# A change to a kernel

A Trainium2 kernel in raw Bass. Each change is traced through the code before it is run; then its result is given, and at the end why.

## The inputs

From the reference program:

~~~python
D_MODEL = 1024
BATCH = 1
SEQ = 256
DEPTH = 2
EPS = 1e-6
GLA_HEADS = 4
GLA_DK = 128
GLA_DV = 256
GLA_GATE_RANK = 16
GLA_GATE_TAU = 16.0
GLA_CHUNK = 64
GLA_PROJ = GLA_HEADS * (2 * GLA_DK + 2 * GLA_DV) + GLA_GATE_RANK
SWA_HEADS = 16
SWA_KV_HEADS = 4
SWA_GROUP = SWA_HEADS // SWA_KV_HEADS
SWA_HEAD_DIM = 64
SWA_WINDOW = 128
SWA_BLOCK = 128
ROT_DIM = SWA_HEAD_DIM // 4
ROPE_THETA = 500000.0
PEER_HEADS = 8
PEER_N_KEYS = 128
PEER_EXPERTS = PEER_N_KEYS * PEER_N_KEYS
PEER_TOPK = 16
PEER_QDIM = 256
PEER_BLOCK = 128
DEPTH_2 = 1
RET_HEADS = 4
RET_DK = 256
RET_DV = 256
RET_CHUNK = 128
MLA_HEADS = 8
MLA_NOPE = 128
MLA_ROPE = 64
MLA_V = 128
MLA_Q_LORA = 384
MLA_KV_LORA = 256
ATTN_BLOCK = 128
ROPE_THETA_2 = 10000.0
N_GROUPS = 4
EXPERTS_PER_GROUP = 8
TOP_K = 2
D_EXPERT = 256
RET_QK_W = RET_HEADS * RET_DK
RET_V_W = RET_HEADS * RET_DV
MLA_V_W = MLA_HEADS * MLA_V
IN_W = sum(SPLITS)
_drawn_inputs = setup_inputs
def setup_inputs(seed=0):
    out = dict(first_inputs(seed))
    for name, value in second_inputs(seed + 1).items():
        if name != "x":
            out[name + "_2"] = value
    return out
def setup_inputs(seed=0):
    import zlib
    import numpy as np
    out = dict(_drawn_inputs(seed))
    spreads = {}
    factors = {'norm_g': 3.077,
     'gla_b_g2': 3.75,
     'gla_norm_g': 5.56,
     'kv_mod_b': 4.792,
     'kv_norm_g': 8.0,
     'swa_sinks': 6.986,
     'norm1_2': 7.397,
     'norm2_2': 4.484,
     'q_norm_2': 8.0,
     'kv_norm_2': 8.0,
     'b_grp_2': 8.0,
     'b_exp_2': 6.089,
     'final_norm_2': 2.844}
    for name, (base, spread) in spreads.items():
        noise = np.random.default_rng([zlib.crc32(name.encode()), seed]).standard_normal(out[name].shape)
        drawn = base * np.exp(spread * noise) if base else spread * noise
        out[name] = __import__('jax').numpy.asarray(drawn.astype(out[name].dtype))
    for name, factor in factors.items():
        out[name] = (out[name] * factor).astype(out[name].dtype)
    return out
~~~

## The kernel

This version passes the check below. Parts that the changes do not touch are left out, as marked.

~~~python
from contextlib import ExitStack
import numpy as np
import concourse.bass as bass
from concourse import mybir
F32 = mybir.dt.float32
F32R = mybir.dt.float32r
I32 = mybir.dt.int32
U32 = mybir.dt.uint32
ALU = mybir.AluOpType
ACT = mybir.ActivationFunctionType
AX = mybir.AxisListType
P = 128
D = 1024
T = 256
DC = D // P
TT = T // P
# ... lines 17 to 25 left out
NG, EG = 4, 8
NE = NG * EG
NEG = -1.0e30
LOW = -3.0e38
RING = 4
HALVES = 4
CH = 1024
STREAM = [
# ... lines 34 to 52 left out
def offsets(table):
    at, out = 0, {}
# ... lines 55 to 63 left out
SO, _ = offsets(STREAM)
# ... lines 65 to 123 left out
def block_program(nc, stream, vecs, xin, pos, wg2, subk, consts, consts_g, consts_s, consts2, out):
    ctx = ExitStack()
    with ctx:
        def sb(name, shape, dt=F32):
            return ctx.enter_context(nc.sbuf_tensor(name, shape, dt))
        ring = [sb(f"ring{i}", [P, CH]) for i in range(RING)]
        xT = sb("xT", [P, DC, T])
        hT = sb("hT", [P, DC, T])
# ... lines 132 to 142 left out
        h_parts = sb("h_parts", [P, 2, DC, T], F32R)
        w_parts = [sb(f"w_parts{i}", [P, 2, CH // 2], F32R) for i in range(HALVES)]
        a_parts = sb("a_parts", [P, 2, 2, T], F32R)
# ... lines 146 to 149 left out
        bank = [ctx.enter_context(nc.psum_tensor(f"bank{i}", [P, 512], F32)) for i in range(8)]
# ... lines 151 to 165 left out
        def sem(name):
            if name not in sems:
                sems[name] = ctx.enter_context(nc.semaphore(name))
            return sems[name]
# ... lines 170 to 180 left out
        landed = [sem(f"landed{i}") for i in range(RING)]
        ring_free = sem("ring_free")
# ... lines 183 to 200 left out
        def _(sp):
            rounds = N_SLOTS // RING
            with sp.Fori(0, rounds) as r:
                for s in range(RING):
                    sp.wait_ge(ring_free, r * RING + (s + 1))
                    sp.dma_start(ring[s][:, :], stream[r * RING + s]).then_inc(landed[s], 16)
            for s in range(N_SLOTS - rounds * RING):
                sp.wait_ge(ring_free, rounds * RING + s + 1)
                sp.dma_start(ring[s][:, :], stream[rounds * RING + s]).then_inc(landed[s], 16)
# ... lines 210 to 225 left out
        def project(pe, name, k, src, tile, n=DC):
# ... lines 227 to 230 left out
            for q in range(n):
                mm = pe.matmul(t[:, 0:T], w[:, q * P:(q + 1) * P], src[:, q, :], start=(q == 0), stop=(q == n - 1))
                if q == 0:
                    mm.then_inc(ring_free, 1)
            mm.then_inc(full_sem(tile), 1)
        def project_tokens(pe, name, src, tile, halves):
            for nh in range(halves):
# ... lines 238 to 242 left out
                for kp in range(4):
                    w = slot(name, nh * 4 + kp)
                    pe.wait_ge(landed_sem(name, nh * 4 + kp), landed_at(name, nh * 4 + kp))
                    for q in range(2):
                        for a in range(TT):
# ... lines 248 to 250 left out
                            if q == 0 and a == 0:
                                mm.then_inc(ring_free, 1)
# ... lines 253 to 256 left out
        def mod_pe(pe):
            pe.sem_inc(ring_free, RING - 1)
            for b in range(4):
                pe.sem_inc(free[b], 1)
            t = open_tile("mod")
            pe.wait_ge(free_sem("mod"), freed("mod") - 1)
            with pe.Fori(0, 40 // RING) as it:
                for s in range(RING):
                    pe.wait_ge(sem("mod_part"), it * RING + (s + 1))
                    column(pe, t[:, bass.ds(it * RING + s, 1)], hT[:, s, 0:P]).then_inc(ring_free, 1)
            column(pe, t[:, 511:512], hT[:, RING - 1, 0:P]).then_inc(full_sem("mod"), 1)
# ... lines 268 to 331 left out
        def peer_pe(pe, l):
# ... lines 333 to 337 left out
            for a in range(TT):
                for h in range(PH):
# ... lines 340 to 344 left out
                    for half in range(2):
                        mm = pe.matmul(t[:, half * NK:(half + 1) * NK], R.q[:, 2 * h + half, a * P:(a + 1) * P],
                                       R.subk[:, half, :], start=True, stop=True)
                    mm.then_inc(full_sem(f"{n}_s{a}{h}"), 1)
            pe.sem_inc(sem(f"{n}_half_free"), HALVES)
# ... lines 350 to 362 left out
            pe.sem_inc(sem(f"{n}_hot_free"), 8)
            pe.sem_inc(sem(f"{n}_table_free"), 2)
            with pe.Fori(0, T // 8) as it:
                for s in range(8):
# ... lines 367 to 369 left out
                    pe.matmul(bank[4 + s // 4][:, (s % 4) * P:(s % 4 + 1) * P], hot[:, s, 0, :], hot[:, s, 1, :],
# ... lines 371 to 376 left out
        def up_pe(pe, l, first, last):
            n, base = f"p{l}", SO[f"peer{l}_u"][0]
            with pe.Fori(first // 4, last // 4) as it:
                for k in range(4):
                    for j in range(2):
                        half = 2 * k + j
                        pe.wait_ge(sem(f"{n}_low"), it * 8 + (half + 1))
                        w = w_parts[half % HALVES]
                        for q in range(4):
                            ws = slice(q * P, (q + 1) * P)
                            for i, (wp, hp) in enumerate(((0, 0), (0, 1), (1, 0))):
                                mm = pe.matmul(bank[k][:, 0:T], w[:, wp, ws], h_parts[:, hp, 4 * j + q, :],
                                               start=(j == 0 and q == 0 and i == 0),
                                               stop=(j == 1 and q == 3 and i == 2))
                                if j == 0 and q == 0 and i == 0:
                                    mm.then_inc(ring_free, 1)
                        mm.then_inc(sem(f"{n}_half_free"), 1)
        def down_pe(pe, l):
            n = f"p{l}"
            for b in range(4, 8):
                pe.matmul(bank[b][:, 0:384], C("cols")[0:1, 5:6].broadcast_to([1, P]), cst[0:1, 0:384],
                          start=True, stop=False, skip_group_check=True)
                pe.matmul(bank[b][:, 384:512], C("cols")[0:1, 5:6].broadcast_to([1, P]), cst[0:1, 0:P],
                          start=False, stop=False, skip_group_check=True)
            with pe.Fori(0, NK // 8) as it:
                for k in range(8):
                    for e in range(2):
                        half = 2 * k + e
                        pe.wait_ge(sem(f"{n}_low"), it * 16 + (2 * NK + half + 1))
                        if e == 0:
                            pe.wait_ge(sem(f"{n}_gated"), it * 8 + (k + 1))
                        w = w_parts[half % HALVES]
                        for a in range(TT):
                            for i, (ap, wp) in enumerate(((0, 0), (0, 1), (1, 0))):
                                mm = pe.matmul(bank[4 + 2 * a + e][:, :], a_parts[:, k % 2, ap, a * P:(a + 1) * P],
                                               w[:, wp, :], start=False, stop=False, skip_group_check=True)
                                if e == 0 and a == 0 and i == 0:
                                    mm.then_inc(ring_free, 1)
                        mm.then_inc(sem(f"{n}_half_free"), 1)
                    if k % 2:
                        m = k // 2
                        pe.wait_ge(sem(f"{n}_part"), it * 4 + (m + 1))
                        column(pe, bank[0][:, bass.ds(it * 4 + m, 1)], hT[:, 4 + m % 2, 0:P]).then_inc(ring_free, 1)
            column(pe, bank[0][:, 511:512], hT[:, 5, 0:P]).then_inc(sem(f"{n}_sum"), 1)
        def back_pe(pe, n):
            pe.wait_ge(sem(f"{n}_ysb"), 4)
            for c in range(DC):
# ... lines 424 to 449 left out
        def swa_pe(pe):
# ... lines 451 to 462 left out
            for c in range(DC):
                project(pe, "swa_q", c, hT, f"w_q{c}")
            for c in range(DC):
# ... lines 466 to 469 left out
            def scores(h, t):
                c, rows = h // 2, slice((h % 2) * SHD, (h % 2 + 1) * SHD)
# ... lines 472 to 478 left out
            attention_pe(pe, "w", SH, scores, lambda h: slice((h // 4) * P, (h // 4 + 1) * P), S.v)
            pe.wait_ge(free_sem("w_o14"), freed("w_o14"))
            pe.wait_ge(free_sem("w_o15"), freed("w_o15"))
            for c in range(DC):
                project(pe, "swa_out", c, A.o, f"w_out{c}")
        def mix_pe(pe):
# ... lines 485 to 501 left out
            for h in range(RH):
                t = open_tile(f"r_s{h}")
                pe.wait_ge(free_sem(f"r_s{h}"), freed(f"r_s{h}") - 1)
                for jb, cols, qs in ((0, slice(0, T), slice(0, T)), (1, slice(T, T + P), slice(P, T))):
# ... lines 506 to 509 left out
            for h in range(RH):
# ... lines 511 to 513 left out
                for e in range(2):
                    vs = slice(h * 256 + e * P, h * 256 + (e + 1) * P)
# ... lines 516 to 537 left out
            for c in range(DC):
                project(pe, "ret_o", c, M.y, f"r_o{c}")
            pe.wait_ge(sem("m_cqn"), 3)
            for k in range(6):
                w = slot("mla_uq", k)
                pe.wait_ge(landed_sem("mla_uq", k), landed_at("mla_uq", k))
                for j in range(2):
# ... lines 545 to 547 left out
                    for q in range(3):
                        mm = pe.matmul(t[:, 0:T], w[:, (3 * j + q) * P:(3 * j + q + 1) * P], M.cq[:, q, :],
                                       start=(q == 0), stop=(q == 2))
                        if j == 0 and q == 0:
                            mm.then_inc(ring_free, 1)
                    mm.then_inc(full_sem(f"m_q{i}"), 1)
            pe.wait_ge(sem("m_ckvn"), 2)
            for k in range(2):
                w = slot("mla_uk", k)
                pe.wait_ge(landed_sem("mla_uk", k), landed_at("mla_uk", k))
                for j in range(4):
                    t = open_tile(f"m_k{4 * k + j}")
                    pe.wait_ge(free_sem(f"m_k{4 * k + j}"), freed(f"m_k{4 * k + j}") - 1)
                    for q in range(2):
                        mm = pe.matmul(t[:, 0:T], w[:, (2 * j + q) * P:(2 * j + q + 1) * P], M.ckv[:, q, :],
                                       start=(q == 0), stop=(q == 1))
                        if j == 0 and q == 0:
                            mm.then_inc(ring_free, 1)
                    mm.then_inc(full_sem(f"m_k{4 * k + j}"), 1)
            for nh in range(2):
                w = slot("mla_uv", nh)
                pe.wait_ge(landed_sem("mla_uv", nh), landed_at("mla_uv", nh))
                for a in range(TT):
                    t = open_tile(f"m_v{nh}{a}")
                    pe.wait_ge(free_sem(f"m_v{nh}{a}"), freed(f"m_v{nh}{a}") - 1)
                    for q in range(2):
                        mm = pe.matmul(t[:, :], M.ckv[:, q, a * P:(a + 1) * P], w[:, q * 512:(q + 1) * 512],
                                       start=(q == 0), stop=(q == 1))
                        if a == 0 and q == 0:
                            mm.then_inc(ring_free, 1)
# ... lines 578 to 583 left out
            def scores(h, t):
# ... lines 585 to 587 left out
                for o, qs, n in ((0, slice(0, P), P), (P, slice(P, T), T)):
# ... lines 589 to 591 left out
            attention_pe(pe, "m", MH, scores, lambda h: slice(h * P, (h + 1) * P), M.vm)
            pe.wait_ge(free_sem("m_o7"), freed("m_o7"))
            pe.wait_ge(free_sem("m_o6"), freed("m_o6"))
            for c in range(DC):
                project(pe, "mla_o", c, A.o, f"m_out{c}")
            pe.wait_ge(sem("merged"), 1)
            for c in range(DC):
                project(pe, "mix_out", c, M.mg, f"mix{c}")
        def moe_pe(pe):
# ... lines 601 to 608 left out
            for a in range(TT):
                for q in range(DC):
                    mm = pe.matmul(t[a][:, 0:NG + NE], hT[:, q, a * P:(a + 1) * P], w[:, q * P:q * P + NG + NE],
                                   start=(q == 0), stop=(q == DC - 1))
                    if a == 0 and q == 0:
                        mm.then_inc(ring_free, 1)
# ... lines 615 to 618 left out
            for a in range(TT):
                mm = pe.transpose(t[0:NE, a * P:(a + 1) * P], E.gate[:, a, :], ident)
            mm.then_inc(full_sem("e_gt"), 1)
            pe.wait_ge(free_sem("e_gt"), freed("e_gt"))
            for e in range(NE // 2):
                t = open_tile(f"e_b{e}")
                pe.wait_ge(free_sem(f"e_b{e}"), freed(f"e_b{e}") - 1)
                for k in range(2):
                    mm = pe.matmul(t[:, k * T:(k + 1) * T], cst[0:NE, 2 * e + k:2 * e + k + 1].broadcast_to([NE, P]),
                                   E.gt[0:NE, :], start=True, stop=True)
# ... lines 629 to 676 stand in the diff
        G, R, A, S, M, E, B, G2 = (Bag() for _ in range(8))
        G2.r2 = None
        ph = Place()
        G.gl = ph(T)
        G.wg2 = ph(4 * P)
        G.cst = ph(NCG)
        G.q = ph(GH * T).rearrange("p (h t) -> p h t", h=GH)
# ... lines 684 to 725 left out
        mark = ph.at
        S.k = ph(4 * T).rearrange("p (c t) -> p c t", c=4)
        S.v = ph(TT * 512).rearrange("p (a n) -> p a n", a=2)
        S.q = ph(8 * T).rearrange("p (c t) -> p c t", c=8)
        S.tmp = ph(T)
        S.cst = ph(NCS)
        S.mask, S.perm = S.cst[:, 0:384], S.cst[:, 384:384 + P]
# ... lines 733 to 756 left out
        E.l = ph(TT * (NG + NE)).rearrange("p (a n) -> p a n", a=2)
        E.g8 = ph(TT * 8).rearrange("p (a n) -> p a n", a=2)
        E.m8 = ph(TT * 8).rearrange("p (a n) -> p a n", a=2)
        E.i8 = ph(TT * 8).rearrange("p (a n) -> p a n", a=2)
        E.if8 = ph(TT * 8).rearrange("p (a n) -> p a n", a=2)
        E.oh = ph(TT * NG).rearrange("p (a n) -> p a n", a=2)
        E.x8 = ph(TT * 8).rearrange("p (a n) -> p a n", a=2)
        E.w = ph(TT * 8).rearrange("p (a n) -> p a n", a=2)
        E.tmp = ph(TT * NE).rearrange("p (a n) -> p a n", a=2)
        E.ew = ph(TT * 8).rearrange("p (a n) -> p a n", a=2)
        E.ew2 = ph(TT * 8).rearrange("p (a n) -> p a n", a=2)
        E.gate = ph(TT * NE).rearrange("p (a n) -> p a n", a=2)
        E.gt = ph(T)
        E.gb = ph(NE * T).rearrange("p (e t) -> p e t", e=NE)
        E.sa = ph(2 * 512).rearrange("p (s n) -> p s n", s=2)
        E.hp = ph(2 * 512).rearrange("p (s n) -> p s n", s=2)
        E.hid = ph(2 * 512).rearrange("p (s f t) -> p s f t", s=2, f=2)
# ... lines 774 to 799 left out
        def copy_act(act, dst, name, src=None, func=ACT.Copy):
# ... lines 801 to 814 left out
        def gla_act(act):
# ... lines 816 to 834 left out
            for h in range(GH):
# ... lines 836 to 838 left out
                act.activation(G.sq[:, h % 2, :, :], bank[4 + h][:, :].rearrange("p (e t) -> p e t", e=2),
# ... lines 840 to 842 left out
        def peer_act(act, l):
# ... lines 844 to 850 left out
            base = SO[f"peer{l}_u"][0]
            def high(i_k, count, landing, table):
                slot_ = (table + i_k) % RING
                act.wait_ge(landed[slot_], landing)
                for j in range(2):
                    half = 2 * i_k + j
                    act.wait_ge(sem(f"{n}_half_free"), count + (j + 1))
                    act.activation(w_parts[half % HALVES][:, 0, :], ring[slot_][:, j * 512:(j + 1) * 512],
                                   ACT.Copy).then_inc(sem(f"{n}_high"), 1)
            def gelu(i, k, count):
                act.wait_ge(sem(f"{n}_half_free"), HALVES + count)
                act.activation(W[:, i, :], bank[k][:, 0:T], ACT.Gelu).then_inc(sem(f"{n}_gelu"), 1)
            def tile_at(i):
                return 16 * ((base + i) // RING + 1)
            high(0, 0, tile_at(0), base)
            for part, (first, last) in enumerate(((0, ROUTE_TILE // 2), (ROUTE_TILE // 2, ROUTE_TILE), (ROUTE_TILE, NK - 4))):
# ... lines 867 to 872 left out
                with act.Fori(first // 4, last // 4) as it:
                    for k in range(4):
                        high((k + 1) % 4, it * 8 + 2 * (k + 1), it * 16 + tile_at(k + 1), base)
                        gelu(bass.ds(it * 4 + k, 1), k, it * 8 + 2 * (k + 1))
            for i in range(NK - 4, NK):
                if i + 1 < NK:
                    high((i + 1) % 4, 2 * (i + 1), tile_at(i + 1), base)
                gelu(slice(i, i + 1), i % 4, 2 * (i + 1))
            base = SO[f"peer{l}_v"][0]
            with act.Fori(0, NK // 8) as it:
                for k in range(8):
                    c = base + k + k // 2
                    act.wait_ge(landed[c % RING], it * 48 + 16 * (c // RING + 1))
                    for j in range(2):
                        half = 2 * k + j
                        act.wait_ge(sem(f"{n}_half_free"), it * 16 + (2 * NK + half + 1))
                        act.activation(w_parts[half % HALVES][:, 0, :], ring[c % RING][:, j * 512:(j + 1) * 512],
                                       ACT.Copy).then_inc(sem(f"{n}_high"), 1)
                    if k == 0:
                        act.wait_ge(sem(f"{n}_table_free"), 2 + T // 4)
                    act.activation(a_parts[:, k % 2, 0, :], W[:, bass.ds(it * 8 + k, 1), :].rearrange("p i t -> p (i t)"),
                                   ACT.Copy).then_inc(sem(f"{n}_ahigh"), 1)
            back_act(act, n)
        def back_act(act, n):
            act.wait_ge(sem(f"{n}_sum"), 1)
            for a in range(4):
                act.activation(B.y[:, a, :], bank[4 + a][:, :], ACT.Copy).then_inc(signal(f"{n}_ysb"), 1)
                act.wait_ge(sem(f"{n}_ysb"), signalled(f"{n}_ysb"))
        def attention_act(act, n, heads):
            for h in range(heads):
                for b, cols in ((0, slice(0, P)), (1, slice(P, 3 * P))):
# ... lines 904 to 912 left out
        def swa_act(act):
# ... lines 914 to 919 left out
            for c in range(DC):
# ... lines 921 to 926 left out
        def mix_act(act):
# ... lines 928 to 934 left out
            for c in range(8):
                copy_act(act, M.g[:, c, :], f"r_g{c}", func=ACT.Silu)
# ... lines 937 to 957 left out
            root_act(act, "ckv", G2.r2)
            for i in range(12):
                copy_act(act, M.qn[:, i, :] if i < 8 else M.qp[:, i - 8, :], f"m_q{i}")
            for i in range(8):
                copy_act(act, M.kn[:, i, :], f"m_k{i}")
            for nh in range(2):
                for a in range(TT):
# ... lines 965 to 970 stand in the diff
            act.wait_ge(sem("e_gexp"), signalled("e_gexp"))
            act.wait_ge(sem("e_vx"), 1)
            act.activation(E.w[:, :, 0:1], E.w[:, :, 0:1], ACT.Exp).then_inc(signal("e_vexp"), 1)
            act.wait_ge(sem("e_vexp"), signalled("e_vexp"))
# ... lines 975 to 984 stand in the diff
            for dst, src in ((vec[:, :], vecs), (cst[:, :], consts), (xT[:, :, :], xin.rearrange("c p t -> p c t")),
                             (G.z.rearrange("p h t -> p (h t)")[:, 0:T].bitcast(I32), pos), (G.wg2[0:RANK, :], wg2),
                             (G.cst, consts_g)):
                act.dma_start(dst, src).then_inc(sem("loaded"), 16)
            act.wait_ge(sem("loaded"), 16 * N_LOADS)
            mod_act(act)
            act.wait_ge(full_sem("mod"), filled("mod"))
# ... lines 992 to 1035 left out
        def inv_root_dve(dve, u, r, tiles, width):
            for i, (tile, part) in enumerate(tiles):
# ... lines 1038 to 1043 left out
            dve.sem_inc(sem("norm_mean"), 1)
# ... lines 1045 to 1056 left out
        def norm_dve(dve, u, gains, shifts, dst=None):
            inv_root_dve(dve, u, rs[:, :], [(f"n{u}_ss", rs[:, :])], D)
            dst = hT if dst is None else dst
            dve.tensor_tensor(dst[:, :, :], xT[:, :, :], rs[:, :].unsqueeze(1).broadcast_to([P, DC, T]),
                                         ALU.mult).then_inc(signal("dve_step"), 1)
            dve.wait_ge(sem("dve_step"), signalled("dve_step"))
            for c in range(DC):
# ... lines 1064 to 1070 left out
        def parts_dve(dve, n):
            dve.tensor_copy(h_parts[:, 0, :, :], hT[:, :, :]).then_inc(signal("dve_step"), 1)
            dve.wait_ge(sem("dve_step"), signalled("dve_step"))
            dve.tensor_tensor(h_parts[:, 1, :, :], hT[:, :, :], h_parts[:, 0, :, :].bitcast(F32), ALU.subtract).then_inc(sem(f"{n}_hparts"), 1)
        def update_dve(dve, tile, gate):
            for c in range(DC):
# ... lines 1077 to 1081 left out
        def wrap(dve, r, tmp):
            for op, lim, step in ((ALU.is_gt, PI_IN, -TWO_PI), (ALU.is_lt, -PI_IN, TWO_PI)):
                dve.tensor_scalar(tmp, r, lim, step, op, ALU.mult).then_inc(signal("dve_step"), 1)
# ... lines 1085 to 1089 left out
        def mod_dve(dve):
# ... lines 1091 to 1114 left out
            dve.sem_inc(sem("rope_args"), 1)
# ... lines 1116 to 1123 left out
        def gains_dve(dve, which):
            for i, g, at in which:
                dve.scalar_tensor_tensor(gain[:, i, :], modv[:, at:at + 8], 1.0, V(g), ALU.add, ALU.mult).then_inc(signal("dve_step"), 1)
            dve.wait_ge(sem("dve_step"), signalled("dve_step"))
        def partial_dve(dve):
            with dve.Fori(0, 40 // RING) as it:
                for s in range(RING):
                    dve.wait_ge(landed[s], it * 16 + 16)
                    dve.wait_ge(ring_free, it * RING + s)
                    part = hT[:, s, 0:P]
                    for q in range(DC):
                        w = ring[s][:, q * P:(q + 1) * P]
# ... lines 1136 to 1139 left out
                        if q < DC - 1:
                            ins.then_inc(sem("mod_step"), 1)
                            dve.wait_ge(sem("mod_step"), it * (RING * (DC - 1)) + (s * (DC - 1) + q + 1))
                    ins.then_inc(sem("mod_part"), 1)
        def mod(at):
            return modv[:, at:at + 8]
# ... lines 1146 to 1169 left out
        def gla_dve(dve):
# ... lines 1171 to 1196 left out
            dve.tensor_tensor(kd4, k4, z4[:, :, GC - 1:GC].broadcast_to([P, GH * NCH, GC]), ALU.mult).then_inc(signal("g_kd"), 1)
# ... lines 1198 to 1203 left out
            for h in range(GH):
                dve.wait_ge(full_sem(f"g_s{h}"), filled(f"g_s{h}"))
                t = tile_of(f"g_s{h}")
                dve.tensor_tensor(G.sm[:, h, :].rearrange("p (b t) -> p b t", b=2),
                                               t[:, 0:T].rearrange("p (b t) -> p b t", b=2),
                                               G.cst[:, 0:P].unsqueeze(1).broadcast_to([P, 2, P]), ALU.mult).then_inc(free_sem(f"g_s{h}"), 1)
                dve.wait_ge(free_sem(f"g_s{h}"), freed(f"g_s{h}"))
            for n in range(NCH - 1):
                for h in range(GH):
# ... lines 1213 to 1222 left out
                    dve.sem_inc(sem("g_state"), 1)
            inv_root_dve(dve, "g", G.r, [(f"g_ss{h}", G.r[:, h, :]) for h in range(GH)], GDV)
            for h in range(GH):
                for e in range(2):
                    dve.scalar_tensor_tensor(G.o[:, 2 * h + e, :], bank[4 + h][:, e * T:(e + 1) * T],
# ... lines 1228 to 1232 left out
        def peer_dve(dve, l):
            n = f"p{l}"
            iota16 = iota[:, 0:TOPK]
            parts_dve(dve, n)
            for a in range(TT):
# ... lines 1238 to 1262 left out
                dve.tensor_tensor(c4, v4[:, :, 0, :].unsqueeze(3).broadcast_to([P, PH, TOPK, TOPK]),
                                             v4[:, :, 1, :].unsqueeze(2).broadcast_to([P, PH, TOPK, TOPK]), ALU.add).then_inc(signal("dve_step"), 1)
# ... lines 1265 to 1287 left out
                dve.tensor_tensor(R.cs, R.cs, R.sum[:, 0:8].unsqueeze(2).broadcast_to([P, PH, TOPK]),
                                            ALU.subtract).then_inc(signal(f"{n}_cs"), 1)
# ... lines 1290 to 1299 left out
                for f, (rank, wide) in enumerate(((R.caf, R.cand), (R.cbf, R.cand2))):
                    w3 = wide.rearrange("p h (k x) -> p (h k) x", x=TOPK)
                    w4 = wide.rearrange("p h (k x) -> p h k x", x=TOPK)
                    dve.tensor_tensor(w3, rank.unsqueeze(2).broadcast_to([P, P, TOPK]),
                                                 iota16.unsqueeze(1).broadcast_to([P, P, TOPK]), ALU.is_equal).then_inc(signal("dve_step"), 1)
                    dve.wait_ge(sem("dve_step"), signalled("dve_step"))
                    dve.tensor_tensor(w4, w4, i4[:, :, f, :].unsqueeze(2).broadcast_to(
# ... lines 1307 to 1315 left out
                dve.tensor_tensor(R.pick[:, a, 2, :].rearrange("p (h k) -> p h k", h=PH), R.cs,
                                            R.sum[:, 8:16].unsqueeze(2).broadcast_to([P, PH, TOPK]), ALU.mult).then_inc(signal(f"{n}_picked"), 1)
# ... lines 1318 to 1325 left out
            def apply_tables(it, k):
                dve.wait_ge(sem(f"{n}_hot_free"), it * 8 + (8 + 4 * k + 4))
                part = W[:, :, bass.ds(it * 8 + 4 * k, 4)]
                dve.tensor_tensor(part, part, bank[4 + k][:, :].rearrange("p (t i) -> p i t", t=4),
                                  ALU.mult).then_inc(sem(f"{n}_table_free"), 1)
            def one_hots(it, s):
                dve.wait_ge(sem(f"{n}_hot_free"), it * 8 + (s + 1))
                tok = bass.ds(it * 8 + s, 1)
# ... lines 1334 to 1338 left out
            with dve.Fori(0, T // 8 - 1) as it:
# ... lines 1340 to 1345 left out
            base = SO[f"peer{l}_v"][0]
            with dve.Fori(0, NK // 8) as it:
                for k in range(8):
                    c = base + k + k // 2
                    for j in range(2):
                        half = 2 * k + j
                        dve.wait_ge(sem(f"{n}_high"), it * 16 + (2 * NK + half + 1))
                        w = w_parts[half % HALVES]
                        dve.tensor_tensor(w[:, 1, :], ring[c % RING][:, j * 512:(j + 1) * 512],
                                          w[:, 0, :].bitcast(F32), ALU.subtract).then_inc(sem(f"{n}_low"), 1)
                    dve.wait_ge(sem(f"{n}_ahigh"), it * 8 + (k + 1))
                    dve.tensor_tensor(a_parts[:, k % 2, 1, :], W[:, bass.ds(it * 8 + k, 1), :].rearrange("p i t -> p (i t)"),
                                      a_parts[:, k % 2, 0, :].bitcast(F32), ALU.subtract).then_inc(sem(f"{n}_gated"), 1)
            dve.wait_ge(sem(f"{n}_sum"), 1)
            lo, hi = ((40, 104), (104, 160))[l]
            dve.tensor_tensor(modv[:, lo:hi], bank[0][:, 0:hi - lo], V("mod_b")[:, lo:hi], ALU.add).then_inc(sem(f"{n}_mods"), 1)
# ... lines 1362 to 1365 left out
        def attention_dve(dve, n, heads, scale, mask, sinks, outp):
# ... lines 1367 to 1375 left out
            if sinks is not None:
                sk = sinks.unsqueeze(1).broadcast_to([P, 2, heads])
# ... lines 1378 to 1381 left out
                dve.tensor_tensor(A.m, sk, A.m, ALU.subtract).then_inc(signal("dve_step"), 1)
# ... lines 1383 to 1386 left out
            dve.sem_inc(sem(f"{n}_max"), 1)
# ... lines 1388 to 1394 left out
            for h in range(heads):
                for b, cols in ((0, slice(0, P)), (1, slice(P, 3 * P))):
# ... lines 1397 to 1413 left out
        def swa_dve(dve):
# ... lines 1415 to 1417 left out
            for c in range(DC):
                rotate_dve(dve, S.q[:, c, :], f"w_r{c}", rope_c[:, :], rope_s[:, :], S.tmp, "w_qr")
            def outp(h, t):
                rows = slice((h % 2) * SHD, (h % 2 + 1) * SHD)
# ... lines 1422 to 1425 left out
        def mix_dve(dve):
            dve.wait_ge(sem("loaded2"), 16)
            c2 = lambda name: M.cst[:, C2O[name][0]:C2O[name][1]]
            cosb = c2("rcos").unsqueeze(1).broadcast_to([P, RH, T])
            sinb = c2("rsin").unsqueeze(1).broadcast_to([P, RH, T])
            for name, x in (("q", M.q), ("k", M.k)):
# ... lines 1432 to 1444 left out
                dve.tensor_tensor(x1, x1, t1, ALU.subtract).then_inc(signal("r_rot"), 1)
# ... lines 1446 to 1455 left out
            for h in range(RH):
# ... lines 1457 to 1459 left out
                dve.scalar_tensor_tensor(y, t[:, 0:T].unsqueeze(1).broadcast_to([P, 2, T]), -1.0 / 256, y,
                                                      ALU.mult, ALU.add).then_inc(free_sem(f"r_mean{h}"), 1)
                dve.wait_ge(free_sem(f"r_mean{h}"), freed(f"r_mean{h}"))
                dve.sem_inc(sem("r_cent"), 1)
# ... lines 1464 to 1481 left out
            for c in range(DC):
# ... lines 1483 to 1496 left out
            for c in range(DC):
                dve.wait_ge(full_sem(f"m_out{c}"), filled(f"m_out{c}"))
                t = tile_of(f"m_out{c}")
                dve.tensor_tensor(M.gm[:, c, :], t[:, 0:T], M.gm[:, c, :], ALU.mult).then_inc(free_sem(f"m_out{c}"), 1)
                dve.wait_ge(free_sem(f"m_out{c}"), freed(f"m_out{c}"))
            dve.tensor_tensor(M.mg, M.gr, M.gm, ALU.add).then_inc(signal("merged"), 1)
# ... lines 1503 to 1508 stand in the diff
                dve.wait_ge(full_sem(f"e_l{a}"), filled(f"e_l{a}"))
                t = tile_of(f"e_l{a}")
                dve.tensor_tensor(E.l[:, a, :], t[:, 0:NG + NE], V("rb"), ALU.add).then_inc(free_sem(f"e_l{a}"), 1)
                dve.wait_ge(free_sem(f"e_l{a}"), freed(f"e_l{a}"))
            dve.tensor_copy(E.g8[:, :, 0:NG], E.l[:, :, 0:NG]).then_inc(signal("dve_step"), 1)
            dve.wait_ge(sem("dve_step"), signalled("dve_step"))
# ... lines 1515 to 1526 left out
            def iota_b(k):
                return iota[:, 0:k].unsqueeze(1).broadcast_to([P, TT, k])
            def bc(ap, k):
                return ap.broadcast_to([P, TT, k])
# ... lines 1531 to 1533 left out
            dve.tensor_tensor(E.x8, E.g8, bc(E.m8[:, :, 0:1], 8), ALU.subtract).then_inc(signal("e_gx"), 1)
            dve.wait_ge(sem("e_gx"), signalled("e_gx"))
            t4 = E.tmp.rearrange("p a (g e) -> p a g e", g=NG)
            l4 = E.l[:, :, NG:NG + NE].rearrange("p a (g e) -> p a g e", g=NG)
            dve.tensor_tensor(t4, l4, E.oh.unsqueeze(3).broadcast_to([P, TT, NG, EG]), ALU.mult).then_inc(signal("dve_step"), 1)
# ... lines 1539 to 1542 left out
            dve.tensor_tensor(E.w[:, :, 0:1], E.m8[:, :, 1:2], E.m8[:, :, 0:1], ALU.subtract).then_inc(signal("e_vx"), 1)
# ... lines 1544 to 1557 left out
                dve.tensor_tensor(dst, dst, bc(E.w[:, :, 2 + k:3 + k], EG), ALU.mult).then_inc(signal("dve_step"), 1)
                dve.wait_ge(sem("dve_step"), signalled("dve_step"))
            dve.tensor_tensor(E.ew, E.ew, E.ew2, ALU.add).then_inc(signal("dve_step"), 1)
            dve.wait_ge(sem("dve_step"), signalled("dve_step"))
            dve.tensor_tensor(E.gate.rearrange("p a (g e) -> p a g e", g=NG),
                                        E.oh.unsqueeze(3).broadcast_to([P, TT, NG, EG]),
                                        E.ew.unsqueeze(2).broadcast_to([P, TT, NG, EG]), ALU.mult).then_inc(signal("e_gate"), 1)
# ... lines 1565 to 1579 stand in the diff
            with pool.Fori(0, NK // 4) as it:
                for k in range(4):
                    for j in range(2):
                        half = 2 * k + j
                        pool.wait_ge(sem(f"{n}_high"), it * 8 + (half + 1))
                        w = w_parts[half % HALVES]
                        pool.tensor_tensor(w[:, 1, :], ring[(base + k) % RING][:, j * 512:(j + 1) * 512],
                                           w[:, 0, :].bitcast(F32), ALU.subtract).then_inc(sem(f"{n}_low"), 1)
            pool.wait_ge(sem(f"{n}_hot_free"), 8 + T)
            base = SO[f"peer{l}_v"][0]
            prod = hT[:, 0:4, :].rearrange("p c t -> p (c t)")
            for first, last, col in ((0, 16, 0),) if l == 0 else ((0, 2, 0), (2, 16, 8)):
                c_b = cact[:, col:col + 8].unsqueeze(2).broadcast_to([P, DC, P])
                with pool.Fori(first, last) as it:
                    for m in range(4):
                        c = base + 3 * m + 2
                        pool.wait_ge(landed[c % RING], it * 48 + 16 * (c // RING + 1))
                        pool.tensor_tensor(prod.rearrange("p (k n) -> p k n", k=DC),
                                           ring[c % RING][:, :].rearrange("p (k n) -> p k n", k=DC), c_b,
# ... lines 1599 to 1606 left out
                        pool.wait_ge(sem(f"{n}_half_free"), it * 16 + (HALVES + 2 * NK + 4 * m - 3))
# ... lines 1608 to 1643 left out
def layout(x):
    S = {}
# ... lines 1646 to 1655 left out
    for l in range(2):
        S[f"peer{l}_q"] = slots_out_features(x["peer_w_q"][l])
        S[f"peer{l}_u"] = x["peer_u"][l].reshape(NK, P, DC, P).transpose(0, 3, 2, 1).reshape(NK, P, CH)
# ... lines 1659 to 1663 left out
    w = np.broadcast_to(w, (D, 2, SKV, 2, SHD))
# ... lines 1665 to 1682 left out
    r[:, :NG], r[:, NG:NG + NE] = x["w_grp_2"][0], x["w_exp_2"][0]
    S["router"] = slots_out_features(r)
    w1 = x["w1_2"][0].reshape(NE, DC, P, 2, P).transpose(0, 3, 2, 1, 4).reshape(NE, 2, P, CH)
    w3 = x["w3_2"][0].reshape(NE, DC, P, 2, P).transpose(0, 3, 2, 1, 4).reshape(NE, 2, P, CH)
    w2 = x["w2_2"][0].reshape(NE, 2, P, CH)
    parts = [w1[0], w3[0]]
    for e in range(1, NE):
        parts += [w1[e], w3[e], w2[e - 1]]
    S["moe"] = np.concatenate(parts + [w2[NE - 1]])
    stream = np.empty((N_SLOTS, P, CH), np.float32)
    for name, n in STREAM:
        stream[SO[name][0]:SO[name][1]] = S.pop(name)
    def cols(*a):
        return np.concatenate([np.ascontiguousarray(v).reshape(-1, P).T for v in a], 1)
    rows = lambda v: np.broadcast_to(v.reshape(1, -1), (P, v.size))
# ... lines 1698 to 1704 left out
    return {
        "stream": stream,
        "vecs": np.ascontiguousarray(np.concatenate([V[n] for n, _ in VECS], 1)),
        "xin": np.ascontiguousarray(x["x"][0].T).reshape(DC, P, T),
        "pos": np.ascontiguousarray(np.broadcast_to(x["positions"].reshape(1, T), (P, T))),
# ... lines 1710 to 1713 left out
def kernel(**inputs):
# ... lines 1715 to 1720 left out
    out = nc.dram_tensor("out", (DC, P, T), F32, kind="ExternalOutput").ap()
    global DBG
    DBG = nc.dram_tensor("dbg", (6, DC, P, T), F32, kind="ExternalOutput").ap()
# ... lines 1724 to 1729 left out
~~~

## The check

Each version is built for the chip and then run in the instruction-level simulator with its race detector on. The run must end, and the outputs must be finite and agree with the reference within bounds. A version can fail by a data race, a semaphore race, a deadlock, NaN or inf, wrong values, a read of memory that it has not written, or a refusal by the build. The simulator fills memory that was never written with NaN and refuses most reads of bytes that still belong to an earlier tile. The race detector takes semaphore waits and drains, with what follows from them, as order. Queue order serves between TensorE's matmuls and transposes, except in the row-tile case below; on another engine it does not order a compute instruction's write after an earlier compute instruction's read, whatever the distance. It also counts as data races, when nothing orders them, two engines on one PSUM bank and 32-partition quadrant, reads included; two matmuls from different row tiles of one tiling mode into one bank and quadrant; and two Pool instructions in which different Q7 cores both read or both write the same 16 partitions, the cores being counted from each operand's start partition. A wait on an engine's compute instruction covers its earlier compute instructions. Most reads of SBUF or PSUM bytes last written under another tensor's name are refused, padding included.

## Change 1, to the kernel above

~~~diff
--- before.py
+++ after.py
@@ -629,48 +629,53 @@
                 mm.then_inc(full_sem(f"e_b{e}"), 1)
             for e in range(NE // 2 - 4, NE // 2):
                 pe.wait_ge(free_sem(f"e_b{e}"), freed(f"e_b{e}"))
-            base = SO["moe"][0]
-            def at(k):
-                c = base + k
-                return c % RING, 16 * (c // RING + 1)
-            def up(par, k, step):
+            pe.sem_inc(sem("e_half_free"), HALVES)
+            pe.wait_ge(sem("e_hparts"), 1)
+            def up(e_par, k, step):
                 for m in range(2):
                     for f in range(2):
-                        w, t0 = at(k + 2 * m + f)
-                        pe.wait_ge(landed[w], step(t0))
-                        for q in range(DC):
-                            mm = pe.matmul(bank[2 * par + m][:, f * T:(f + 1) * T], ring[w][:, q * P:(q + 1) * P],
-                                           hT[:, q, :], start=(q == 0), stop=(q == DC - 1))
-                            if q == 0:
-                                mm.then_inc(ring_free, 1)
-                mm.then_inc(sem("e_up"), 1)
-            def down(par, k, step, hidden, start=False, stop=False):
-                pe.wait_ge(sem("e_hid"), hidden)
+                        for j in range(2):
+                            half = 2 * (k + 2 * m + f) + j
+                            pe.wait_ge(sem("e_low"), step(half + 1))
+                            w = w_parts[half % HALVES]
+                            for q in range(4):
+                                for i, (wp, hp) in enumerate(((0, 0), (0, 1), (1, 0))):
+                                    mm = pe.matmul(bank[2 * e_par + m][:, f * T:(f + 1) * T],
+                                                   w[:, wp, q * P:(q + 1) * P], h_parts[:, hp, 4 * j + q, :],
+                                                   start=(j == 0 and q == 0 and i == 0),
+                                                   stop=(j == 1 and q == 3 and i == 2))
+                                    if j == 0 and q == 0 and i == 0:
+                                        mm.then_inc(ring_free, 1)
+                            mm.then_inc(sem("e_half_free"), 1)
+            def down(k, step, hidden, start=False, stop=False):
+                pe.wait_ge(sem("e_hlow"), hidden)
                 for f in range(2):
-                    w, t0 = at(k + f)
-                    pe.wait_ge(landed[w], step(t0))
-                    for a in range(TT):
-                        for e in range(2):
-                            mm = pe.matmul(bank[4 + 2 * a + e][:, :], E.hid[:, par, f, a * P:(a + 1) * P],
-                                           ring[w][:, e * 512:(e + 1) * 512], start=(start and f == 0),
-                                           stop=(stop and f == 1))
-                            if a == 0 and e == 0:
-                                mm.then_inc(ring_free, 1)
-                return mm
-            same = lambda t0: t0
+                    for e in range(2):
+                        half = 2 * (k + f) + e
+                        pe.wait_ge(sem("e_low"), step(half + 1))
+                        w = w_parts[half % HALVES]
+                        for a in range(TT):
+                            for i, (ap, wp) in enumerate(((0, 0), (0, 1), (1, 0))):
+                                mm = pe.matmul(bank[4 + 2 * a + e][:, :], a_parts[:, ap, f, a * P:(a + 1) * P],
+                                               w[:, wp, :], start=(start and f == 0 and i == 0),
+                                               stop=(stop and f == 1 and i == 2))
+                                if e == 0 and a == 0 and i == 0:
+                                    mm.then_inc(ring_free, 1)
+                        mm.then_inc(sem("e_sum" if stop and f == 1 and e == 1 else "e_half_free"), 1)
+            same = lambda n: n
             up(0, 0, same)
             up(1, 4, same)
-            down(0, 8, same, 1, start=True)
+            down(8, same, 1, start=True)
             with pe.Fori(0, 7) as it:
                 for j in range(4):
                     k = 10 + 6 * j
-                    step = lambda t0: it * (16 * 24 // RING) + t0
+                    step = lambda n: it * 48 + n
                     up(j % 2, k, step)
-                    down((1 + j) % 2, k + 4, step, it * 4 + (2 + j))
-            for e in (29, 30):
-                up((e + 1) % 2, 10 + 6 * (e - 1), same)
-                down(e % 2, 14 + 6 * (e - 1), same, e + 1)
-            down(1, 6 * NE - 2, same, NE, stop=True).then_inc(sem("e_sum"), 1)
+                    down(k + 4, step, it * 4 + (2 + j))
+            for e in (30, 31):
+                up(e % 2, 6 * e - 2, same)
+                down(6 * e + 2, same, e)
+            down(6 * NE - 2, same, NE, stop=True)
             back_pe(pe, "e")
         class Bag:
             pass
@@ -965,6 +970,9 @@
                     copy_act(act, M.vm[:, a, nh * 512:(nh + 1) * 512], f"m_v{nh}{a}", lambda t: t[:, :])
             attention_act(act, "m", MH)
             attention_copies_act(act, "m", MH)
+        def moe_slot(k):
+            c = SO["moe"][0] + k
+            return c % RING, 16 * (c // RING + 1)
         def moe_act(act):
             act.wait_ge(sem("e_gx"), 1)
             act.activation(E.x8, E.x8, ACT.Exp).then_inc(signal("e_gexp"), 1)
@@ -975,10 +983,39 @@
             copy_act(act, E.gt[0:NE, :], "e_gt", lambda t: t[0:NE, 0:T])
             for e in range(NE // 2):
                 copy_act(act, E.gb[:, 2 * e:2 * e + 2, :], f"e_b{e}", lambda t: t[:, :].rearrange("p (e t) -> p e t", e=2))
-            with act.Fori(0, NE // 2) as it:
-                for s in range(2):
-                    act.wait_ge(sem("e_up"), it * 2 + (s + 1))
-                    act.activation(E.sa[:, s, :], bank[2 * s][:, :], ACT.Silu).then_inc(sem("e_silu"), 1)
+            def highs(slots, step, land):
+                for k in slots:
+                    s, t0 = moe_slot(k)
+                    act.wait_ge(landed[s], land(t0))
+                    for j in range(2):
+                        half = 2 * k + j
+                        act.wait_ge(sem("e_half_free"), step(half + 1))
+                        act.activation(w_parts[half % HALVES][:, 0, :], ring[s][:, j * 512:(j + 1) * 512],
+                                       ACT.Copy).then_inc(sem("e_high"), 1)
+            def silu(par, up_halves):
+                act.wait_ge(sem("e_half_free"), up_halves)
+                act.activation(E.sa[:, par, :], bank[2 * par][:, :], ACT.Silu).then_inc(sem("e_silu"), 1)
+            def hidden_high(par, hidden):
+                act.wait_ge(sem("e_hid"), hidden)
+                act.activation(a_parts[:, 0, :, :], E.hid[:, par, :, :], ACT.Copy).then_inc(sem("e_hhigh"), 1)
+            def expert(k, par, hidden, step, land):
+                highs((k, k + 1), step, land)
+                silu(par, step(2 * k + HALVES - (4 if k > 4 else 0)))
+                highs((k + 2, k + 3), step, land)
+                hidden_high(par, hidden)
+                highs((k + 4, k + 5), step, land)
+            same = lambda n: n
+            highs(range(4), same, same)
+            expert(4, 0, 1, same, same)
+            with act.Fori(0, 7) as it:
+                for j in range(4):
+                    expert(10 + 6 * j, (1 + j) % 2, it * 4 + (2 + j), lambda n: it * 48 + n,
+                           lambda n: it * (16 * 24 // RING) + n)
+            for e in (30, 31):
+                expert(6 * e - 2, (e - 1) % 2, e, same, same)
+            silu(1, 2 * (6 * NE - 2 - 2) + HALVES + 0)
+            hidden_high(1, NE)
+            highs((6 * NE - 2, 6 * NE - 1), same, same)
             back_act(act, "e")
         @block.scalar
         def _(act):
@@ -1503,6 +1540,7 @@
             dve.wait_ge(sem("merged"), signalled("merged"))
             update_dve(dve, "mix", mod(112 + 16))
         def moe_dve(dve):
+            parts_dve(dve, "e")
             dve.memset(E.g8, LOW).then_inc(signal("dve_step"), 1)
             dve.wait_ge(sem("dve_step"), signalled("dve_step"))
             for a in range(TT):
@@ -1565,15 +1603,44 @@
             dve.wait_ge(sem("e_gate"), signalled("e_gate"))
             for e in range(NE // 2 - 4, NE // 2):
                 dve.wait_ge(free_sem(f"e_b{e}"), freed(f"e_b{e}"))
-            with dve.Fori(0, NE // 2) as it:
-                for s in range(2):
-                    dve.wait_ge(sem("e_silu"), it * 2 + (s + 1))
-                    dve.tensor_tensor(E.hp[:, s, :], E.sa[:, s, :], bank[2 * s + 1][:, :], ALU.mult)\
-                       .then_inc(sem("e_prod"), 1)
-                    dve.wait_ge(sem("e_prod"), it * 2 + (s + 1))
-                    dve.tensor_tensor(E.hid[:, s, :, :], E.hp[:, s, :].rearrange("p (f t) -> p f t", f=2),
-                                      E.gb[:, bass.ds(it * 2 + s, 1), :].broadcast_to([P, 2, T]), ALU.mult)\
-                       .then_inc(sem("e_hid"), 1)
+            def lows(slots, step):
+                for k in slots:
+                    for j in range(2):
+                        half = 2 * k + j
+                        dve.wait_ge(sem("e_high"), step(half + 1))
+                        w = w_parts[half % HALVES]
+                        dve.tensor_tensor(w[:, 1, :], ring[moe_slot(k)[0]][:, j * 512:(j + 1) * 512],
+                                          w[:, 0, :].bitcast(F32), ALU.subtract).then_inc(sem("e_low"), 1)
+            def hidden(par, e, count):
+                dve.wait_ge(sem("e_silu"), count)
+                dve.tensor_tensor(E.hp[:, par, :], E.sa[:, par, :], bank[2 * par + 1][:, :], ALU.mult)\
+                   .then_inc(sem("e_prod"), 1)
+                dve.wait_ge(sem("e_prod"), count)
+                dve.tensor_tensor(E.hid[:, par, :, :], E.hp[:, par, :].rearrange("p (f t) -> p f t", f=2),
+                                  E.gb[:, e, :].broadcast_to([P, 2, T]), ALU.mult)\
+                   .then_inc(sem("e_hid"), 1)
+            def hidden_low(par, count):
+                dve.wait_ge(sem("e_hhigh"), count)
+                dve.tensor_tensor(a_parts[:, 1, :, :], E.hid[:, par, :, :], a_parts[:, 0, :, :].bitcast(F32),
+                                  ALU.subtract).then_inc(sem("e_hlow"), 1)
+            def expert(k, par, e, count, step):
+                lows((k, k + 1), step)
+                hidden(par, e, count)
+                lows((k + 2, k + 3), step)
+                hidden_low(par, count)
+                lows((k + 4, k + 5), step)
+            same = lambda n: n
+            lows(range(4), same)
+            expert(4, 0, slice(0, 1), 1, same)
+            with dve.Fori(0, 7) as it:
+                for j in range(4):
+                    expert(10 + 6 * j, (1 + j) % 2, bass.ds(it * 4 + (1 + j), 1), it * 4 + (2 + j),
+                           lambda n: it * 48 + n)
+            for e in (30, 31):
+                expert(6 * e - 2, (e - 1) % 2, slice(e - 1, e), e, same)
+            hidden(1, slice(NE - 1, NE), NE)
+            hidden_low(1, NE)
+            lows((6 * NE - 2, 6 * NE - 1), same)
             update_dve(dve, "e_y", mod(112 + 40))
         def peer_pool(pool, l):
             n, base = f"p{l}", SO[f"peer{l}_u"][0]
~~~

### Trace

1. The hunks, in order.
 - PE `moe_pe`: `up` and `down` move to F32R parts. They use `w_parts` (4 halves), `h_parts`, `a_parts`, banks 0-3 and 4-7, and `e_half_free`, `e_low`, `e_hlow`, `e_hparts`, `e_sum`, `ring_free`. `landed` waits and `e_up` go.
 - ACT helper `moe_slot`: slot number to ring index and landing count.
 - ACT `moe_act`: `highs`, `silu`, `hidden_high`, `expert`, with `e_high`, `e_silu`, `e_hhigh`.
 - DVE `moe_dve` head: `parts_dve(dve, "e")` writes `h_parts` from `hT`.
 - DVE `moe_dve` tail: `lows`, `hidden`, `hidden_low`, `expert`, with `e_low`, `e_hid`, `e_prod`, `e_hlow`.

2. Slot order against `layout`. The stream is w1[0], w3[0] (slots 0-3), then w1[e], w3[e], w2[e-1]. `up(0, 0)` takes 0-3, `up(1, 4)` takes 4-7, `down(8)` takes 8-9. Loop trip 0, j=0 takes 10-13 and 14-15; trip 6, j=3 has k = 28 + 144 = 172 and ends at slot 177. Then e=30: 178-181 and 182-183; e=31: 184-187 and 188-189; last `down(190)`. That is 192 slots. One trip is 24 slots: 48 halves, 96 on each `landed`. Both match the steps, and 48 is a multiple of 4, so `half % HALVES` holds.

3. Can a `w_parts` half be overwritten early? ACT waits `e_half_free` at half+1. PE first adds 4, then one per consumed half. Half h therefore needs h-3 consumed, that is halves 0..h-4, the last user of the same buffer. Half 27 needs 28, so 24 consumed. DVE's low waits on `e_high`, so it follows that. Closed.

4. Can the ring be overwritten while ACT or DVE reads it? SP loads slot n at `ring_free` n+1; with the initial 3 this is the first matmul of slot n-3. That matmul waited for `e_low` of slot n-3, which covers the DVE reads of slot n-4, and each DVE low waited for its `e_high`. One `ring_free` increment per slot remains: in `up` at `j == 0 and q == 0 and i == 0`, in `down` at `e == 0 and a == 0 and i == 0`. Closed.

5. `h_parts`: `parts_dve` waits for its first copy before the subtract, and PE waits `e_hparts`. Earlier peer matmuls on it precede mix results that DVE has consumed. Whether DVE waited for the end of `norm_dve` stands in left-out lines; `peer_dve` enters `parts_dve` the same way.

6. PSUM flags. In `up` each half bank starts its own group after the other finishes; the Trainium skill's PSUM page says a start clears bits over the bank, not data, so the f=0 result survives. In `down`, `start` falls on f=0, i=0 for each (a, e), the first write of each bank 4-7. Closed.

7. Does `silu` read a finished bank? For k=4 it waits 8+4 = 12: 8 halves consumed, `up` of expert 0. For k=10 it waits 20: 16 consumed, slots 0-7, expert 1. For k=184 it waits 368: 364 consumed, through slot 181, expert 30. The final one waits 2*188 + 4 + 0 = 380: 376 consumed, through slot 187, expert 31. The next `up` into the same banks follows a `down` that waited `e_hlow`, hence both readers. Closed as to banks 0-3.

8. `E.sa`, `E.hp`, `E.hid`. ACT rewrites `E.sa[par]` after having waited `e_hid` for the expert before. DVE's `e_silu` wait brings in that same `e_hid`, so the old `E.hp` read is done. `E.hid` is rewritten after an `e_prod` wait on a later DVE instruction, and DVE waited the earlier `e_hhigh`. Closed.

9. Deadlock on the first trips: `highs(4,5)` need at most 8 consumed, which `lows(0..3)` feed; `silu` at 12 then lets `hidden` go. `highs(6,7)` need up to 12 consumed, fed by `lows(4,5)`, which DVE issues before `hidden`. `highs(8,9)` need up to 16, fed by `lows(6,7)`. `down(8)` needs `e_hlow` 1, issued before `lows(8,9)`. No cycle. At the end, half 383 needs 384, reached once `down(188)` is through.

10. Can `hidden_high` overwrite `a_parts[:, 0, :, :]` while the preceding `down` still reads it? There is a single copy of `a_parts` in this phase. In `expert(10, ...)`, `highs((k + 2, k + 3), ...)` comes before `hidden_high`; its half 27 waits 28, so 24 halves are consumed, and that includes `down(8)`, halves 16-19. For k=184, half 375 waits 376, so 372 consumed, which covers `down(182)`, halves 364-367. The loop and both tail experts close through those highs.

11. The last call has no such highs before it:
 `silu(1, 2 * (6 * NE - 2 - 2) + HALVES + 0)`
 `hidden_high(1, NE)`
 `highs((6 * NE - 2, 6 * NE - 1), same, same)`
 The preceding `down` is `down(188)`, halves 376-379, reading `a_parts` of expert 30. Its end is `e_half_free` 384. ACT's highest wait so far is 380, met both by half 379's wait and by this `silu`; only 376 halves are certain to be consumed. Does `e_hid` at 32 bring more? DVE's `hidden(1, slice(NE - 1, NE), NE)` waits `e_silu` 32 and its own `e_prod`. Before it stand `lows(188, 189)`, waiting on `e_high`, which ACT raises before PE consumes them. Neither chain carries a PE count above 380.

12. So ACT's copy into `a_parts[:, 0, :, :]` is unordered with PE's reads of `a_parts[:, ap, f, ...]` with ap = 0 in `down(188)`. DVE's `hidden_low(1, NE)` waits only `e_hhigh`, so its write of `a_parts[:, 1, :, :]` is equally unordered with those matmuls. The half 380 wait at 381 and the half 383 wait at 384 come after both writes.

13. Weighing. Slots, halves, bank reuse and the steady loop all close. The uncovered access is the last hidden copy against `down(188)`. No semaphore orders it on any schedule, so a race detector that counts waits should report it whether or not the bytes collide. Wrong values for expert 30 would be only a possible consequence. The forecast is a data race on `a_parts`, late in the run.

Verdict before the run: it fails with a data race (chance of passing: 5 in 100).

### Result

The version failed with a data race.

~~~text
RaceCondition: Single-core race (core 0)
WRITE(a_parts) without proper synchronization with prior op READ(a_parts) which is PE instruction #15635, but this WRITE is only synchronized with PE instructions through #15627.
Prior Instruction I-5048 :  PE Matmult out=[dt.float32@bank5_set:[[512, 128], [1, 512]]] in=[dt.float32r@w_parts1_set+512:[[1024, 128], [1, 512]], dt.float32r@a_parts_set:[[1024, 128], [1, 128]]] start_tensor_calc=False stop_tensor_calc=False tile_size=(128, 128) tile_position=(0, 0) 
Current Instruction I-7375 : ACT Activation wait:S[e_hid]>=32 out=[dt.float32r@a_parts_set:[[1024, 128], [1, 512]]] in=[dt.float32@arena_set+13392:[[32768, 128], [1, 512]], 0, 1, 0] func=ActivationFunctionType.Copy  update:S[e_hhigh]++1
~~~

## Trying a fix

Steps 11 and 12 found this fault. The ACT write waiting `e_hid` at 32 is `hidden_high(1, NE)`; the prior read, PE #15635 into bank5 from `w_parts1`, fits half 377 of `down(188)`. The last `silu` wait must reach 384, which also orders `hidden_low(1, NE)`.

~~~diff
--- before.py
+++ after.py
@@ -1014,5 +1014,5 @@
             for e in (30, 31):
                 expert(6 * e - 2, (e - 1) % 2, e, same, same)
-            silu(1, 2 * (6 * NE - 2 - 2) + HALVES + 0)
+            silu(1, 2 * (6 * NE - 2 - 2) + HALVES + 4)
             hidden_high(1, NE)
             highs((6 * NE - 2, 6 * NE - 1), same, same)
~~~

The wait becomes 384: 4 initial credits plus halves 0 to 379, so all of `down(188)` precedes both writes to `a_parts`. No deadlock follows: that `down` needs `e_hlow` 31 and lows through half 379, whose highs ACT issues before this wait and whose lows DVE issues before `hidden(1, ...)`. Halves 380 to 383 still wait at most 384. A later fault in the tail or in the values remains possible but unlikely. Chance of passing: 92 in 100.

The patched version passed the check.

The run confirms the wait of 384 and shows neither a deadlock nor a wrong value; the patched version was not run on a chip. It adds more order than needed: `silu(1, ...)` needs only 380, since `down(188)` touches neither bank 2 nor `E.sa`. Given up is the overlap of that Silu and the products after it with `down(188)`. A separate wait just before `hidden_high(1, NE)` would keep it, so it was not the `silu` wait itself that had to reach 384. In the body that overlap is absent too: `highs((k, k + 1), ...)` stands before `silu` and already waits for 2 * k + 4. By the code, the last `highs` call moved before `hidden_high(1, NE)` would give the order as well, since its half 383 waits for 384.

## Why change 1 failed

The deciding rule comes from the code: with four initial credits, a copy into `a_parts` is safe from the reads of the `down` before it once `e_half_free` has reached 4 plus the number of all halves up to the end of that `down`, here 2 * 190 + 4 = 384.

Before the change the hidden values had two copies in `E.hid`, chosen by parity, and `down` read them there; `a_parts` had no part in this phase.

On a chip (not run) harm is possible: the Trainium skill's architecture page calls unsynced concurrent access to one memory a real hazard.

The trace in hindsight. Steps 11 and 12 decided it, and their counts hold when recounted, as do 192 slots, 20, 368 and 384. Step 12's second write, by `hidden_low(1, NE)`, was not the pair reported; in the patched version it inherits the order through `e_hhigh`. That step places the waits at 381 and 384 after both writes; they follow ACT's own write in program order, but nothing orders them against DVE's. Step 5 rested on left-out lines for `norm_dve`; the patched version's run found no race there.

To carry over. When a pipelined loop over a single-copy buffer is peeled, recount in the tail which wait guarded the overwrite in the body. Here the body's `highs((k, k + 1), ...)` already carried that wait: for k=10 its half 23 waits for 24, which covers `down(8)`, and the wait for 28 that step 10 names only comes later. The last expert had no such `highs` before `hidden_high`.
